# A change to a kernel

A Trainium2 kernel in Tile for eight cores. Each change is traced through the code before it is run; then its result is given, and at the end why.

## The inputs

From the reference program:

~~~python
D_MODEL = 2048
BATCH = 1
SEQ = 256
DEPTH = 1
HEAD_DIM = 128
MOBA_HEADS = 8
MOBA_BLOCK = 256
MOBA_TOPK = 3
DSA_HEADS = 8
IDX_HEADS = 16
IDX_DIM = 64
DSA_TOPK_MAX = 256
D_FF = 4 * D_MODEL
ROPE_THETA = 10000.0
Q_CHUNK = 32
RMS_EPS = 1e-6
MOBA_W = MOBA_HEADS * HEAD_DIM
DSA_W = DSA_HEADS * HEAD_DIM
IN_SIZES = (3 * MOBA_W, 3 * DSA_W, IDX_HEADS * IDX_DIM, IDX_DIM, IDX_HEADS, D_MODEL, D_MODEL)
D_IN = 3 * MOBA_W + 3 * DSA_W + IDX_HEADS * IDX_DIM + IDX_DIM + IDX_HEADS + 2 * D_MODEL
kernel_name = 'hybrid_moba_dsa_gated_block'
_drawn_inputs = setup_float32
def setup_float32(seed: int = 0) -> dict:
    key = jax.random.key(0)
    ks = jax.random.split(key, 16)
    f32 = jnp.float32
    def nrm(k, shape, fan_in, mult=1.0):
        return jax.random.normal(k, shape, f32) * (mult * fan_in ** -0.5)
    def gain(k):
        return 1.0 + 0.02 * jax.random.normal(k, (DEPTH, D_MODEL), f32)
    return {
        'x': jax.random.normal(ks[0], (BATCH, SEQ, D_MODEL), f32),
        'c': jax.random.normal(ks[1], (BATCH, D_MODEL), f32),
        'w_ada': nrm(ks[2], (DEPTH, D_MODEL, 6 * D_MODEL), D_MODEL),
        'b_ada': 0.02 * jax.random.normal(ks[3], (DEPTH, 6 * D_MODEL), f32),
        'g_pre_mix': gain(ks[4]),
        'g_post_mix': gain(ks[5]),
        'w_in': nrm(ks[6], (DEPTH, D_MODEL, D_IN), D_MODEL),
        'w_moba_out': nrm(ks[7], (DEPTH, MOBA_W, D_MODEL), MOBA_W),
        'w_dsa_out': nrm(ks[8], (DEPTH, DSA_W, D_MODEL), DSA_W),
        'w_o': nrm(ks[9], (DEPTH, D_MODEL, D_MODEL), D_MODEL),
        'g_pre_ffn': gain(ks[10]),
        'g_post_ffn': gain(ks[11]),
        'w_ff1': nrm(ks[12], (DEPTH, D_MODEL, D_FF), D_MODEL),
        'w_ff2': nrm(ks[13], (DEPTH, D_FF, D_MODEL), D_FF),
    }
def setup_float32(seed=0):
    import zlib
    import numpy as np
    out = dict(_drawn_inputs(seed))
    spreads = {}
    factors = {'g_post_mix': 5.017, 'g_pre_ffn': 19.365, 'g_post_ffn': 22.533}
    for name, (base, spread) in spreads.items():
        noise = np.random.default_rng([zlib.crc32(name.encode()), seed]).standard_normal(out[name].shape)
        drawn = base * np.exp(spread * noise) if base else spread * noise
        out[name] = __import__('jax').numpy.asarray(drawn.astype(out[name].dtype))
    for name, factor in factors.items():
        out[name] = (out[name] * factor).astype(out[name].dtype)
    return out
def setup_inputs():
    return {k: jnp.asarray(v).astype(jnp.bfloat16) for k, v in setup_float32(0).items()}
~~~

## The kernel

This version passes the check below.

~~~python
import numpy as np
import ml_dtypes
import concourse.bass as bass
from concourse import mybir
SH = ("core_a", "core_b", "hbm")
D = 2048
EPS = 1e-6
NEG = -1.0e30
def input_shard_spec():
    return {
        "w_ada": (None, SH, None),
        "c": (None, SH),
        "w_moba_out": (None, None, SH),
        "w_dsa_out": (None, None, SH),
        "w_o": (None, None, SH),
        "w_ff1": (None, None, SH),
        "w_ff2": (None, SH, None),
    }
def _tables():
    def rope(half):
        inv = np.power(10000.0, -np.arange(half, dtype=np.float32) / np.float32(half)).astype(np.float32)
        ang = np.arange(256, dtype=np.float32)[None, :] * inv[:, None]
        c, s = np.cos(ang), np.sin(ang)
        reps = 128 // half
        return np.tile(c, (reps, 1)), np.tile(s, (reps, 1))
    def perm(dim):
        half = dim // 2
        m = np.zeros((dim, dim), np.float32)
        for i in range(half):
            m[i + half, i] = -1.0
            m[i, i + half] = 1.0
        return m
    cm, sm = rope(64)
    ci, si = rope(32)
    p64 = perm(64)
    permI = np.zeros((128, 128), np.float32)
    permI[:64, :64] = p64
    permI[64:, 64:] = p64
    dupI = np.zeros((128, 128), np.float32)
    dupI[:64, :64] = np.eye(64)
    dupI[:64, 64:] = np.eye(64)
    dupP = np.zeros((128, 128), np.float32)
    dupP[:64, :64] = p64
    dupP[:64, 64:] = p64
    q = np.arange(128)
    t = np.stack([q, q + 128], 1)
    cb = np.where(np.arange(256)[None, None, :] <= t[:, :, None], 0.0, NEG).astype(np.float32)
    sel = np.zeros((128, 2, 32), np.float32)
    for p in range(128):
        for j in range(2):
            sel[p, j, j * 16 + p % 16] = 1.0
    blk = (q[:, None] // 8 == q[None, :] // 8).astype(np.float32) / D
    eye = np.eye(128, dtype=np.float32)
    rope_t = dict(ci=ci, si=si, cm=cm, sm=sm)
    mats = dict(permI=permI, dupI=dupI, dupP=dupP, sel=sel.reshape(128, 64), blk=blk, permM=perm(128),
                cb=cb.reshape(128, 512),
                cbp=cb.reshape(128, 2, 2, 8, 16).transpose(0, 1, 3, 2, 4).reshape(128, 512))
    selc = np.zeros((128, 8, 128), np.float32)
    for c in range(8):
        for p in range(128):
            selc[p, c, (p % 16) * 8 + c] = 1.0
    pidc = np.zeros((8, 128, 84), np.float32)
    for r in range(8):
        pidc[r, 64 + 2 * r, 0] = 1.0
        pidc[r, 64 + 2 * r + 1, 1] = 1.0
        pidc[r, :, 2] = 1.0 if r < 4 else 0.0
        for t16 in range(16):
            pidc[r, r * 16 + t16, 4 + t16] = 1.0
        own = np.concatenate([np.arange(16) + r * 16, np.arange(16) + r * 16 + 128])
        pidc[r, :, 20:52] = ci[:, own]
        pidc[r, :, 52:84] = si[:, own]
    return eye, rope_t, mats, selc.reshape(128, 1024), pidc
def _pack(d):
    off, cur, arrs = {}, 0, []
    for k, v in d.items():
        off[k] = (cur, v.shape[1])
        cur += v.shape[1]
        arrs.append(v)
    return off, np.concatenate(arrs, axis=1)
def kernel(tc, ins, outs):
    with tc.manual_schedule():
        _body(tc, ins, outs)
def _body(tc, ins, outs):
    nc = tc.nc
    f32, bf = mybir.dt.float32, mybir.dt.bfloat16
    A = mybir.ActivationFunctionType
    Op = mybir.AluOpType
    AX = mybir.AxisListType
    GROUP = [list(range(8))]
    sy, ac = nc.sync, nc.scalar
    V, S, G, PE = nc.vector, nc.scalar, nc.gpsimd, nc.tensor
    eye_np, rope_np, mats_np, selc_np, pidc_np = _tables()
    roff, rnp = _pack(rope_np)
    moff, mnp = _pack(mats_np)
    bfn = ml_dtypes.bfloat16
    eye_d = nc.inline_tensor(eye_np.astype(bfn), name="eye_c")
    rope_d = nc.inline_tensor(rnp, name="rope_c")
    mats_d = nc.inline_tensor(mnp.astype(bfn), name="mats_c")
    selc_d = nc.inline_tensor(selc_np.astype(bfn), name="selc_c")
    pidc_d = nc.inline_tensor(pidc_np, name="pidc_c")
    x = ins["x"][0]
    w_ada = ins["w_ada"][0]
    w_in = ins["w_in"][0]
    w_mo, w_do, w_o = ins["w_moba_out"][0], ins["w_dsa_out"][0], ins["w_o"][0]
    w_ff1, w_ff2 = ins["w_ff1"][0], ins["w_ff2"][0]
    out = outs[0][0]
    from contextlib import ExitStack
    with ExitStack() as es:
        P = es.enter_context(tc.sbuf_pool(name="persist", bufs=1))
        W = es.enter_context(tc.sbuf_pool(name="wreg", bufs=1))
        T = es.enter_context(tc.sbuf_pool(name="temp", bufs=2))
        PS = es.enter_context(tc.psum_pool(name="ps", bufs=8))
        def ps(name, shape=(128, 512), dt=f32):
            return PS.tile(list(shape), dt, name=name, tag="bank")
        def wt(name, shape, dt, kb):
            return W.tile(list(shape), dt, name=name, offset=int(kb * 1024))
        def t256(name, n=256):
            return T.tile([128, n], f32, name=name, tag="f256", bufs=8)
        def t512(name):
            return T.tile([128, 2, 256], f32, name=name, tag="f512", bufs=5)
        def pt(name, shape, dt=f32):
            return P.tile(list(shape), dt, name=name)
        def after(dma, inst):
            tc.add_manual_dep(dma.ins, inst.ins.name,
                              mybir.DependencyInfo(mybir.DependencyClass.Sync, mybir.DependencyReason.DATA),
                              reason="keeps the DMA queues short for an exchange")
            return dma
        m1r = pt("m1r", [128, 8, 32])
        m2r = [pt(f"m2r{i}", [128, 8, n]) for i, n in enumerate((32, 16, 16))]
        scr = pt("scr", [128, 2, 256])
        mkr = pt("mkr", [128, 2, 256], bf)
        yall = pt("yall", [128, 2, 8, 256], bf)
        zall = pt("zall", [128, 2, 8, 256], bf)
        oall = yall
        ssr = pt("ssr", [128, 8, 2])
        kall = pt("kall", [128, 8, 2, 32], bf)
        wall = pt("wall", [128, 8, 32])
        yL = pt("yL", [128, 2, 256], bf)
        r2r = pt("r2r", [128, 2])
        frv = zall[:].rearrange("p a r t -> p (a r t)").rearrange("p (c j n) -> p c j n", c=8, j=2)
        ofin = yall[:].rearrange("p a r t -> p (a r t)").rearrange("p (j r f) -> p j r f", j=2, r=8)
        shared = [m1r, *m2r, scr, mkr, yall, zall, ssr, yL, r2r, kall, wall[64:80]]
        warm = pt("warm", [128, 1])
        V.memset(warm[:], 1.0)
        def table(func):
            S.activation(warm[:], warm[:], func)
        eyeb = pt("eyeb", [128, 128], bf)
        vec1 = pt("vec1", [128, 128], bf)
        vec2 = pt("vec2", [34, 128], bf)
        pidc = pt("pidc", [128, 84])
        xnT = wt("xnT", [128, 16, 256], f32, 0)
        xt = wt("xt", [128, 2, 2048], bf, 16)
        wa1 = wt("wa1", [128, 2, 4096], bf, 24)
        wki = wt("wki", [128, 16, 80], bf, 40)
        wqi = wt("wqi", [128, 16, 128], bf, 42.5)
        wkh, wkl = wt("wkh", [128, 16, 80], bf, 46.5), wt("wkl", [128, 16, 80], bf, 49)
        wqh, wql = wt("wqh", [128, 16, 128], bf, 51.5), wt("wql", [128, 16, 128], bf, 55.5)
        wqkv = wt("wqkv", [128, 3, 16, 256], bf, 59.5)
        wg = wt("wg", [128, 2, 16, 256], bf, 83.5)
        for j in range(2):
            sy.dma_start(out=xt[:, j, :], in_=x[j * 128:(j + 1) * 128, :])
        ac.dma_start(out=eyeb[:], in_=eye_d[:, :])
        ac.dma_start(out=vec2[32:34, :], in_=ins["c"][0].rearrange("(n p) -> n p", p=128))
        ac.dma_start(out=vec1[0:96, :], in_=ins["b_ada"][0].rearrange("(n p) -> n p", p=128))
        ac.dma_start(out=vec1[96:112, :], in_=ins["g_pre_mix"][0].rearrange("(n p) -> n p", p=128))
        ac.dma_start(out=vec1[112:128, :], in_=ins["g_post_mix"][0].rearrange("(n p) -> n p", p=128))
        ac.dma_start(out=vec2[0:16, :], in_=ins["g_pre_ffn"][0].rearrange("(n p) -> n p", p=128))
        ac.dma_start(out=vec2[16:32, :], in_=ins["g_post_ffn"][0].rearrange("(n p) -> n p", p=128))
        table(A.Tanh)
        def kview(ap):
            return ap.rearrange("(k p) c -> p k c", p=128)
        def load_ada(dst, c0, n):
            r = []
            for kt in range(2):
                r.append(sy.dma_start(out=dst[:, kt], in_=w_ada[kt * 128:(kt + 1) * 128, c0:c0 + n]))
            return r
        for h in range(2):
            load_ada(wa1[:, :, h * 2048:(h + 1) * 2048], h * 2048, 2048)
        pid = sy.partition_id()
        sy.dma_start(out=pidc[:], in_=pidc_d[bass.ds(pid, 1), :, :].rearrange("o p c -> (o p) c"))
        sy.dma_start(out=wki[:], in_=kview(w_in[:, 7168:7248]))
        def load_wqi(hf):
            return sy.dma_start(out=wqi[:, hf * 8:(hf + 1) * 8],
                                in_=kview(w_in[hf * 1024:(hf + 1) * 1024, bass.ds(6144 + pid * 128, 128)]))
        load_wqi(0)
        cc = es.enter_context(
            tc.collective(replica_groups=GROUP, shared_outs=[s if isinstance(s, bass.AP) else s[:] for s in shared], sems=30)
        )
        sems = list(cc.sems)
        def gather(dst, src, pat, sem=None):
            s = sem if sem is not None else sems.pop(0)
            return s, cc.remote_dma_broadcast_einops(dst, src, remote_sem=s, repeat=pat)
        def a2a(dst, src, pat, sem=None):
            s = sem if sem is not None else sems.pop(0)
            return s, cc.remote_dma_broadcast_einops(dst, src, remote_sem=s, rearrange=pat)
        def rsq(ap):
            V.reciprocal(ap, ap)
            return S.activation(ap, ap, A.Sqrt)
        def sigmoid(dst, src, eng=None):
            S.activation(dst, src, A.Tanh, scale=0.5)
            (eng or V).tensor_scalar(dst, dst, 0.5, 0.5, Op.mult, Op.add)
        eyef = pt("eyef", [128, 128])
        G.tensor_copy(out=eyef[:], in_=eyeb[:])
        ones = pt("ones", [128, 128])
        G.memset(ones[:], 1.0)
        onesd = pt("onesd", [128, 1], bf)
        G.memset(onesd[:], 1.0)
        ones8 = pt("ones8", [8, 128])
        G.memset(ones8[:], 1.0 / D)
        pv = ps("pv", (128, 256), bf)
        PE.transpose(pv[:, 0:128], vec1[:], eyeb[:])
        PE.transpose(pv[:, 128:162], vec2[:], eyeb[0:34, 0:34])
        vec = pt("vec", [128, 162])
        V.tensor_copy(out=vec[:], in_=pv[:, 0:162])
        bada = vec[:, 0:96]
        g_pre, g_post = vec[:, 96:112], vec[:, 112:128]
        g2_pre, g2_post = vec[:, 128:144], vec[:, 144:160]
        ssq = pt("ssq", [128, 2])
        rx = pt("rx", [128, 2])
        dg = pt("dg", [128, 2, 128])
        sqj = wt("sqj", [128, 2048], bf, 46.5)
        S.activation(sqj[:], xt[:, 0, :], A.Square, accum_out=ssq[:, 0:1])
        th = pt("th", [128, 2])
        cs = pt("cs", [128, 2])
        csb = pt("csb", [128, 2, 2], bf)
        sigmoid(th[:], vec[:, 160:162])
        V.tensor_tensor(cs[:], th[:], vec[:, 160:162], Op.mult)
        V.tensor_copy(out=csb[:, :, 0], in_=cs[:])
        V.tensor_tensor(csb[:, :, 1], cs[:], csb[:, :, 0], Op.subtract)
        S.activation(sqj[:], xt[:, 1, :], A.Square, accum_out=ssq[:, 1:2])
        table(A.Sqrt)
        pxs = []
        xT = pt("xT", [128, 16, 256], bf)
        def xpose(g):
            px = ps("px", (128, 4, 256), bf)
            for i in range(4):
                kt = g * 4 + i
                for j in range(2):
                    PE.transpose(px[:, i, j * 128:(j + 1) * 128], xt[:, j, kt * 128:(kt + 1) * 128], eyeb[:])
            pxs.append(px)
        for g in range(4):
            xpose(g)
        def keep_clock(n):
            wm = ps("wm")
            for _ in range(n):
                PE.matmul(wm[:], lhsT=eyeb[:], rhs=xT[:, 0:2, :].rearrange("p a b -> p (a b)"), start=True, stop=True)
        V.tensor_scalar(rx[:], ssq[:], 1.0 / D, EPS, Op.mult, Op.add)
        rsq(rx[:])
        V.tensor_copy(out=xT[:, 0:4, :], in_=pxs[0][:])
        S.copy(out=xT[:, 4:8, :], in_=pxs[1][:])
        def ada_mm(pm, wa, n0, n1):
            for n in range(n0, n1):
                for kt in range(2):
                    PE.matmul(pm[:, n, :], lhsT=wa[:, kt, n * 128:(n + 1) * 128], rhs=csb[:, kt, :],
                              start=kt == 0, stop=kt == 1)
        def ada_red(pm, name):
            m = pt("m" + name, [128, 32])
            return m, V.tensor_reduce(m[:], pm[:], axis=AX.X, op=Op.add)
        def ada_gather(m, dst):
            s, inc = gather(dst[:], m[:], "R p f -> S p R f")
            cc.wait_inc(s, inc, acquire=[dst[:]])
        def ada_sum(src, b, name):
            mod = pt("mod" + name, [128, 32])
            V.tensor_reduce(mod[:], src[:].rearrange("p r n -> p n r"), axis=AX.X, op=Op.add)
            V.tensor_tensor(mod[:, 0:16], mod[:, 0:16], b[0], Op.add)
            V.tensor_tensor(mod[:, 16:32], mod[:, 16:32], b[1], Op.add)
            return mod
        pm1 = ps("pm1", (128, 32, 2))
        ada_mm(pm1, wa1, 0, 16)
        for j in range(2):
            V.tensor_scalar(dg[:, j, :], eyef[:], rx[:, j:j + 1], None, Op.mult)
        prb = ps("prb", (128, 288))
        PE.matmul(prb[:, 0:256], lhsT=ones[:], rhs=dg[:].rearrange("p a b -> p (a b)"), start=True, stop=True)
        rba = pt("rba", [128, 288])
        S.copy(out=rba[:, 0:256], in_=prb[:, 0:256])
        rb, rbo = rba[:, 0:256], rba[:, 256:288]
        rb4 = rb.rearrange("p (o t) -> p o t", o=1).broadcast_to((128, 4, 256))
        def make_xn(g, eng, src=None):
            eng.tensor_tensor(xnT[:, g * 4:g * 4 + 4, :], src[:, g * 4:g * 4 + 4, :] if src is not None else pxs[g][:], rb4, Op.mult)
        for g in (2, 3):
            S.copy(out=xT[:, g * 4:g * 4 + 4, :], in_=pxs[g][:])
        table(A.Exp)
        ada_mm(pm1, wa1, 16, 32)
        m1, m1_done = ada_red(pm1, "1")
        ada_gather(m1, m1r)
        sel16b = pt("sel16b", [128, 16], bf)
        V.tensor_copy(out=sel16b[:], in_=pidc[:, 4:20])
        dgo = pt("dgo", [128, 2, 16])
        for j in range(2):
            V.tensor_scalar(dgo[:, j, :], pidc[:, 4:20], rx[:, j:j + 1], None, Op.mult)
        make_xn(0, V)
        pxo = ps("pxo", (128, 16, 32))
        PE.matmul(prb[:, 256:288], lhsT=ones[:], rhs=dgo[:].rearrange("p a b -> p (a b)"), start=True, stop=True)
        for kt in range(16):
            for j in range(2):
                PE.matmul(pxo[:, kt, j * 16:(j + 1) * 16], lhsT=xt[:, j, kt * 128:(kt + 1) * 128], rhs=sel16b[:],
                          start=True, stop=True)
        V.tensor_copy(out=rbo, in_=prb[:, 256:288])
        kn = wt("kn", [128, 16, 32], f32, 46.5)
        for g in (2, 3):
            G.tensor_tensor(xnT[:, g * 4:g * 4 + 4, :], xT[:, g * 4:g * 4 + 4, :], rb4, Op.mult)
        after(load_wqi(1), m1_done)
        mats = pt("mats", [128, mnp.shape[1]], bf)
        ropet = pt("ropet", [128, rnp.shape[1]])
        sy.dma_start(out=mats[:], in_=mats_d[:, :])
        sy.dma_start(out=ropet[:, 0:512], in_=rope_d[:, 0:512])
        def Mb(k):
            o, n = moff[k]
            return mats[:, o:o + n]
        def Rt(k):
            o, n = roff[k]
            return ropet[:, o:o + n]
        base = sy.snap(pid * 256 + (pid >> 2) * 2048)
        def load_qkv(s):
            r = []
            for hf in range(2):
                r.append(sy.dma_start(out=wqkv[:, s, hf * 8:(hf + 1) * 8],
                                      in_=kview(w_in[hf * 1024:(hf + 1) * 1024, bass.ds(base + s * 1024, 256)])))
            return r
        load_qkv(0)
        load_qkv(1)
        def load_gate(s):
            r = []
            for hf in range(2):
                r.append(sy.dma_start(out=wg[:, s, hf * 8:(hf + 1) * 8],
                         in_=kview(w_in[hf * 1024:(hf + 1) * 1024, bass.ds(7248 + s * 2048 + pid * 256, 256)])))
            return r
        mod1 = ada_sum(m1r, (bada[:, 0:16], bada[:, 16:32]), "1")
        sh1 = mod1[:, 0:16]
        G1 = pt("G1", [128, 16])
        V.scalar_tensor_tensor(G1[:], mod1[:, 16:32], 1.0, g_pre, Op.add, Op.mult)
        sh1h = pt("sh1h", [128, 16, 2], bf)
        V.tensor_copy(out=sh1h[:, :, 0], in_=sh1)
        V.tensor_tensor(sh1h[:, :, 1], sh1, sh1h[:, :, 0], Op.subtract)
        def bc32(ap):
            return ap.rearrange("p (k o) -> p k o", o=1).broadcast_to((128, 16, 32))
        khh, khl = wt("khh", [128, 16, 32], bf, 48.5), wt("khl", [128, 16, 32], bf, 49.5)
        V.tensor_tensor(kn[:], pxo[:], rbo.rearrange("p (o t) -> p o t", o=1).broadcast_to((128, 16, 32)), Op.mult)
        V.tensor_tensor(kn[:], kn[:], bc32(G1[:]), Op.mult)
        V.tensor_tensor(kn[:], kn[:], bc32(sh1), Op.add)
        for kt in range(16):
            S.activation(wqh[:, kt, :], wqi[:, kt, :], A.Copy, scale=G1[:, kt:kt + 1])
            if kt == 4:
                S.copy(out=khh[:], in_=kn[:])
        G.tensor_tensor(khl[:], kn[:], khh[:], Op.subtract)
        for kt in range(16):
            V.scalar_tensor_tensor(wql[:, kt, :], wqi[:, kt, :], G1[:, kt:kt + 1], wqh[:, kt, :],
                                   Op.mult, Op.subtract)
        mf = pt("mf", [128, 3 * 128 + 64 + 128])
        G.tensor_copy(out=mf[:], in_=mats[:, 0:576])
        make_xn(1, G, xT)
        def Mf(k):
            o, n = moff[k]
            return mf[:, o:o + n]
        keep_clock(4)
        pbk = ps("pbk", (128, 2))
        for kt in range(16):
            PE.matmul(pbk[:], lhsT=wqi[:, kt, :], rhs=sh1h[:, kt, :], start=kt == 0, stop=kt == 15)
        pk = ps("pk", (128, 32))
        pq = ps("pq", (128, 256))
        def idx_q(part, k0, k1_):
            for kt in range(k0, k1_):
                PE.matmul(pq[:], lhsT=(wqh, wql)[part][:, kt, :], rhs=xT[:, kt, :],
                          start=part == 0 and kt == 0, stop=part == 1 and kt == 15)
        idx_q(0, 0, 8)
        for part, h_ in enumerate((khh, khl)):
            for kt in range(16):
                PE.matmul(pk[0:80, :], lhsT=wki[:, kt, :], rhs=h_[:, kt, :],
                          start=part == 0 and kt == 0, stop=part == 1 and kt == 15)
        idx_q(1, 0, 8)
        kf = pt("kf", [80, 32])
        S.copy(out=kf[:], in_=pk[0:80, :])
        s, inc = gather(wall[64:80], kf[64:80, :], "R p t -> S p R t")
        cc.wait_inc(s, inc, acquire=[wall[64:80]])
        pkd = ps("pkd", (128, 2, 32))
        PE.matmul(pkd[:, 0, :], lhsT=Mf("dupI")[0:64, :], rhs=kf[0:64, :], start=True, stop=True)
        PE.matmul(pkd[:, 1, :], lhsT=Mf("dupP")[0:64, :], rhs=kf[0:64, :], start=True, stop=True)
        idx_q(0, 8, 16)
        idx_q(1, 8, 16)
        kx = pt("kx", [128, 2, 32], bf)
        k1, k2 = pt("k1", [128, 32]), pt("k2", [128, 32])
        V.tensor_tensor(k1[:], pkd[:, 0, :], pidc[:, 20:52], Op.mult)
        V.tensor_tensor(k2[:], pkd[:, 1, :], pidc[:, 52:84], Op.mult)
        V.tensor_tensor(k1[:], k1[:], k2[:], Op.add)
        V.tensor_copy(out=kx[:, 0, :], in_=k1[:])
        k_done = V.tensor_tensor(kx[:, 1, :], k1[:], kx[:, 0, :], Op.subtract)
        s, inc = gather(kall[:].rearrange("p r a t -> p r (a t)"), kx[:].rearrange("p a t -> p (a t)"), "R p f -> S p R f")
        cc.wait_inc(s, inc, acquire=[kall[:]])
        after(sy.dma_start(out=ropet[:, 512:1024], in_=rope_d[:, 512:1024]), k_done)
        load_qkv(2)
        load_gate(0)
        bkq = pt("bkq", [128, 1])
        V.tensor_reduce(bkq[:], pbk[:], axis=AX.X, op=Op.add)
        hhi = pt("hhi", [128, 16, 256], bf)
        def make_h(k0, k1_):
            for kt in range(k0, k1_):
                if kt % 2 == 1:
                    S.activation(hhi[:, kt, :], xnT[:, kt, :], A.Identity, scale=G1[:, kt:kt + 1], bias=sh1[:, kt:kt + 1])
                else:
                    V.tensor_scalar(hhi[:, kt, :], xnT[:, kt, :], G1[:, kt:kt + 1], sh1[:, kt:kt + 1], Op.mult, Op.add)
        make_h(0, 16)
        pp = [None, None]
        def qk_proj(s_, i, k0=0, k1_=16):
            if i == 0 and k0 == 0:
                pp[s_] = ps("pp", (128, 2, 256))
            for kt in range(k0, k1_):
                PE.matmul(pp[s_][:, i, :], lhsT=wqkv[:, s_, kt, i * 128:(i + 1) * 128], rhs=hhi[:, kt, :],
                          start=kt == 0, stop=kt == 15)
        qk_proj(0, 0, 0, 8)
        qf = pt("qf", [128, 256])
        V.tensor_tensor(qf[:], pq[:], rb, Op.mult)
        V.tensor_scalar(qf[:], qf[:], bkq[:, 0:1], None, Op.add)
        prq = ps("prq", (128, 256))
        PE.matmul(prq[:], lhsT=Mf("permI"), rhs=qf[:], start=True, stop=True)
        qk = [None, None]
        cmb = Rt("cm").rearrange("p (o t) -> p o t", o=1).broadcast_to((128, 2, 256))
        smb = Rt("sm").rearrange("p (o t) -> p o t", o=1).broadcast_to((128, 2, 256))
        def rope_main(s_, pool):
            raw = T.tile([128, 2, 256], bf, name="raw")
            S.copy(out=raw[:], in_=pp[s_][:])
            pr = ps("pr", (128, 2, 256))
            PE.matmul(pr[:].rearrange("p a b -> p (a b)"), lhsT=Mb("permM"), rhs=raw[:].rearrange("p a b -> p (a b)"),
                      start=True, stop=True)
            t1, t2 = t512("t3"), t512("t4")
            res = pt(f"qk{s_}", [128, 2, 256], bf)
            if pool:
                S.copy(out=t1[:], in_=pp[s_][:])
                S.copy(out=t2[:], in_=pr[:])
                G.tensor_tensor(t1[:], t1[:], cmb, Op.mult)
                G.tensor_tensor(t2[:], t2[:], smb, Op.mult)
            else:
                V.tensor_tensor(t1[:], pp[s_][:], cmb, Op.mult)
                V.tensor_tensor(t2[:], pr[:], smb, Op.mult)
            G.tensor_tensor(res[:], t1[:], t2[:], Op.add)
            qk[s_] = res
        qt1, qt2 = t256("qt1"), t256("qt2")
        qhi = pt("qhi", [128, 256], bf)
        qlo = pt("qlo", [128, 256], bf)
        V.tensor_tensor(qt1[:], qf[:], Rt("ci"), Op.mult)
        V.tensor_tensor(qt2[:], prq[:], Rt("si"), Op.mult)
        V.tensor_tensor(qt1[:], qt1[:], qt2[:], Op.add)
        S.copy(out=qhi[:], in_=qt1[:])
        V.tensor_tensor(qlo[:], qt1[:], qhi[:], Op.subtract)
        qk_proj(0, 0, 8, 16)
        pw = ps("pw", (128, 2, 2))
        wn = pt("wn", [128, 2, 8, 16])
        G.tensor_copy(out=wn[64:80], in_=wall[64:80].rearrange("p r (j t) -> p j r t", j=2))
        for j in range(2):
            PE.matmul(pw[:, j, :], lhsT=wn[64:80, j].rearrange("p r t -> p (r t)"), rhs=pidc[64:80, 0:2], start=True, stop=True)
        wsb = pt("wsb", [128, 2, 2])
        V.tensor_copy(out=wsb[:], in_=pw[:])
        sc = wt("sc", [128, 2, 256], f32, 57.5)
        rl = []
        cb = Mb("cb").rearrange("p (j s) -> p j s", j=2)
        cbp = Mb("cbp").rearrange("p (j s) -> p j s", j=2)
        for i in range(2):
            psc = ps("psc", (128, 2, 256))
            lo_, hi_ = i * 64, i * 64 + 64
            for j in range(2):
                tt = slice(j * 128, j * 128 + 128)
                PE.matmul(psc[:, j, :], lhsT=qhi[lo_:hi_, tt], rhs=kall[lo_:hi_, :, 0, :], start=True, stop=False)
                PE.matmul(psc[:, j, :], lhsT=qhi[lo_:hi_, tt], rhs=kall[lo_:hi_, :, 1, :], start=False, stop=False)
                PE.matmul(psc[:, j, :], lhsT=qlo[lo_:hi_, tt], rhs=kall[lo_:hi_, :, 0, :], start=False, stop=True)
            r_ = t512("rl")
            S.activation(r_[:], psc[:], A.Relu)
            rl.append(r_)
            for j in range(2):
                sc_done = V.scalar_tensor_tensor(sc[:, j, :], r_[:, j, :], wsb[:, j, i:i + 1],
                                                 cbp[:, j, :] if i == 0 else sc[:, j, :], Op.mult, Op.add)
        s, inc = a2a(scr[:].rearrange("p j s -> p (j s)"), sc[:].rearrange("p j s -> p (j s)"), "R (S t) s -> S (R t) s")
        cc.wait_inc(s, inc, acquire=[scr[:]])
        qk_proj(0, 1)
        after(load_gate(1)[0], sc_done)
        wa2 = [wt("wa2a", [128, 2, 4096], bf, 32)]
        for h, c0 in enumerate((4096, 8192)):
            load_ada(wa2[0][:, :, h * 2048:(h + 1) * 2048], c0, 2048)
        pst = ps("pst", (32, 256))
        sel = Mf("sel").rearrange("p (j m) -> p j m", j=2)
        for j in range(2):
            PE.matmul(pst[:], lhsT=sel[:, j, :], rhs=scr[:, j, :], start=j == 0, stop=j == 1)
        rope_main(0, True)
        qk_proj(1, 0)
        qk_proj(1, 1)
        sc0 = pt("sc0", [32, 256])
        V.tensor_copy(out=sc0[:].rearrange("p (j r t) -> p r j t", j=2, r=8), in_=pst[:].rearrange("p (r j t) -> p r j t", r=8, j=2))
        cur = sc0
        for it in range(8):
            m8 = T.tile([32, 8], f32, name="m8")
            nxt = T.tile([32, 256], f32, name="wk")
            V.max(out=m8[:], in_=cur[:])
            mr = V.match_replace(out=nxt[:], in_to_replace=m8[:], in_values=cur[:], imm_value=-3.0e38)
            cur = nxt
            if it == 6:
                mr7 = mr
        selm = pt("selm", [32, 256], bf)
        sel_done = V.tensor_tensor(selm[:], cur[:], sc0[:], Op.not_equal)
        s, inc = gather(mkr[:, 0, :], selm[0:16, :], "R t s -> S (R t) s")
        _, inc2 = gather(mkr[:, 1, :], selm[16:32, :], "R t s -> S (R t) s", sem=s)
        cc.wait_inc(s, inc + inc2, acquire=[mkr[:]])
        rope_main(1, False)
        qT, kT = qk
        pvv = ps("pvv", (128, 2, 256))
        for j in range(2):
            for kt in range(16):
                PE.matmul(pvv[:, j, :], lhsT=hhi[:, kt, j * 128:(j + 1) * 128], rhs=wqkv[:, 2, kt, :],
                          start=kt == 0, stop=kt == 15)
        v = wt("v", [128, 2, 256], bf, 55)
        S.copy(out=v[:], in_=pvv[:])
        w1 = wt("w1", [128, 16, 1024], bf, 0)
        def load_w1(h, n=1):
            return sy.dma_start(out=w1[:, h * 2:(h + n) * 2], in_=kview(w_ff1[h * 256:(h + n) * 256, :]))
        after(load_w1(0), mr7)
        wout, wo = wt("wout", [128, 16, 256], bf, 59.5), wt("wo", [128, 16, 256], bf, 67.5)
        sy.dma_start(out=wout[:, 0:8], in_=kview(w_mo))
        sy.dma_start(out=wout[:, 8:16], in_=kview(w_do))
        sy.dma_start(out=wo[:], in_=kview(w_o))
        wa2b = [wt("wa2b0", [128, 2, 2048], bf, 75.5)]
        xL = pt("xL", [128, 2, 256], bf)
        xo = x.rearrange("(j s t) (c n) -> s (t c) j n", j=2, s=8, c=8)
        gate = []
        pgs = [None, None]
        def gate_proj(s_, m, k0=0, k1_=16):
            if m == 0 and k0 == 0:
                pgs[s_] = ps("pg", (128, 2, 256))
            for kt in range(k0, k1_):
                PE.matmul(pgs[s_][:, m, :], lhsT=wg[:, s_, kt, m * 128:(m + 1) * 128], rhs=hhi[:, kt, :],
                          start=kt == 0, stop=kt == 15)
            if m == 1 and k1_ == 16:
                gt_ = wt(f"gate{s_}", [128, 2, 256], f32, 48 + 2 * s_)
                sigmoid(gt_[:], pgs[s_][:], G)
                gate.append(gt_)
        scale = 128.0 ** -0.5
        gate_proj(0, 0)
        madd = wt("madd", [128, 2, 256], bf, 52)
        mtmp = t512("mtmp")
        V.tensor_scalar(mtmp[:], mkr[:], pidc[:, 2:3], 1.0, Op.max, Op.subtract)
        V.scalar_tensor_tensor(madd[:], mtmp[:], -NEG, cb, Op.mult, Op.add)
        units = [(i, j) for i in range(2) for j in range(2)]
        psS, st = {}, {}
        for i, j in units:
            n = 128 * (j + 1)
            p_ = ps("psS", (128, n))
            PE.matmul(p_[:], lhsT=qT[:, i, j * 128:(j + 1) * 128], rhs=kT[:, i, 0:n], start=True, stop=False)
            PE.matmul(p_[:], lhsT=eyeb[:], rhs=madd[:, j, 0:n], start=False, stop=True)
            psS[i, j] = p_
        pex, sums, pbs = {}, {}, {}
        for i, j in units:
            n = 128 * (j + 1)
            mx = T.tile([128, 1], f32, name="mx", bufs=4)
            V.tensor_reduce(mx[:], psS[i, j][:], axis=AX.X, op=Op.max)
            V.tensor_scalar(mx[:], mx[:], -scale, None, Op.mult)
            pr_, sm_ = t256("pexp", n), T.tile([128, 1], f32, name="sum", bufs=4)
            S.activation(pr_[:], psS[i, j][:], A.Exp, scale=scale, bias=mx[:], accum_out=sm_[:])
            pex[i, j], sums[i, j] = pr_, sm_
        def softmax_norm(i, j):
            pb_ = T.tile([128, 128 * (j + 1)], bf, name=f"pb{j}", bufs=2)
            V.reciprocal(sums[i, j][:], sums[i, j][:])
            V.tensor_scalar(pb_[:], pex[i, j][:], sums[i, j][:], None, Op.mult)
            pbs[i, j] = pb_
        for i, j in units[:3]:
            softmax_norm(i, j)
        gate_proj(0, 1)
        yT = pt("yT", [128, 2, 256], bf)
        y_done = None
        for i in range(2):
            PT = wt(f"PT{i}", [128, 384], bf, 53 + 0.75 * i)
            ppt = ps("ppt", (128, 384), bf)
            PE.transpose(ppt[:, 0:128], pbs[i, 0][:], eyeb[:])
            PE.transpose(ppt[:, 128:256], pbs[i, 1][:, 0:128], eyeb[:])
            PE.transpose(ppt[:, 256:384], pbs[i, 1][:, 128:256], eyeb[:])
            V.tensor_copy(out=PT[:], in_=ppt[:])
            if i == 0:
                softmax_norm(1, 1)
            gate_proj(1, 0, 4 * i, 4 * i + 4)
            po = ps("po", (128, 256))
            PE.matmul(po[:], lhsT=v[:, 0, i * 128:(i + 1) * 128], rhs=PT[:, 0:256], start=True, stop=False)
            PE.matmul(po[:, 128:256], lhsT=v[:, 1, i * 128:(i + 1) * 128], rhs=PT[:, 256:384], start=False, stop=True)
            y_done = S.copy(out=yT[:, i, :], in_=po[:])
            s, inc = gather(yall[:, i], yT[:, i, :], "R p t -> S p R t")
            cc.wait_inc(s, inc, acquire=[yall[:, i]])
        gate_proj(1, 0, 8, 16)
        gate_proj(1, 1)
        sg = gate
        table(A.Sqrt)
        after(load_w1(1), y_done)
        sh2_loads = load_ada(wa2b[0], 6144, 2048)
        zT = pt("zT", [128, 2, 256], bf)
        pab = [ps("pab", (128, 2, 256)) for _ in range(2)]
        z_done = None
        for m in range(2):
            for i in range(2):
                for br in range(2):
                    for r in range(4):
                        PE.matmul(pab[m][:, br, :], lhsT=wout[:, br * 8 + r * 2 + i, m * 128:(m + 1) * 128],
                                  rhs=yall[:, i, br * 4 + r, :], start=i == 0 and br == 0 and r == 0,
                                  stop=i == 1 and br == 1 and r == 3)
        for m in range(2):
            z1, z2 = t256("z1"), t256("z2")
            V.tensor_tensor(z1[:], pab[m][:, 0, :], sg[0][:, m, :], Op.mult)
            V.tensor_tensor(z2[:], pab[m][:, 1, :], sg[1][:, m, :], Op.mult)
            z_done = V.tensor_tensor(zT[:, m, :], z1[:], z2[:], Op.add)
            s, inc = gather(zall[:, m], zT[:, m, :], "R p t -> S p R t")
            cc.wait_inc(s, inc, acquire=[zall[:, m]])
        after(sh2_loads[1], z_done)
        sy.dma_start(out=xL[:], in_=xo[bass.ds(pid, 1)].rearrange("o p j n -> (o p) j n"))
        def ada3(h, pm=None):
            if pm is None:
                pm = ps("pm3", (128, 16, 2))
                ada_mm(pm, wa2b[h], 0, 16)
            m = pt(f"m3{h}", [128, 16])
            V.tensor_reduce(m[:], pm[:], axis=AX.X, op=Op.add)
            ada_gather(m, m2r[1 + h])
        def mod3(h, dst):
            V.tensor_reduce(dst[:], m2r[1 + h][:].rearrange("p r n -> p n r"), axis=AX.X, op=Op.add)
            V.tensor_tensor(dst[:], dst[:], bada[:, 48 + 32 * h:64 + 32 * h], Op.add)
        pm2 = ps("pm2", (128, 32, 2))
        ada_mm(pm2, wa2[0], 0, 32)
        m2, _ = ada_red(pm2, "2")
        ada_gather(m2, m2r[0])
        wa2b.append(wt("wa2b1", [128, 2, 2048], bf, 32))
        keep_clock(1)
        mod2 = ada_sum(m2r[0], (bada[:, 32:48], bada[:, 64:80]), "2")
        A1, G2, AG2 = pt("A1", [128, 16]), pt("G2", [128, 16]), pt("AG2", [128, 16])
        V.tensor_tensor(A1[:], mod2[:, 0:16], g_post, Op.mult)
        V.scalar_tensor_tensor(G2[:], mod2[:, 16:32], 1.0, g2_pre, Op.add, Op.mult)
        V.tensor_tensor(AG2[:], A1[:], G2[:], Op.mult)
        xG = xT
        def make_xg(k0, k1_):
            for kt in range(k0, k1_):
                V.tensor_scalar(xG[:, kt, :], xT[:, kt, :], G2[:, kt:kt + 1], None, Op.mult)
        yo = pt("yo", [128, 2, 256], bf)
        sq2 = pt("sq2", [128, 2, 256], bf)
        pss = ps("pss", (128, 2))
        poo = [ps("poo", (128, 256)) for _ in range(2)]
        for hf in range(2):
            for n in range(2):
                for r in range(8):
                    PE.matmul(poo[n][:], lhsT=wo[:, r * 2 + hf, n * 128:(n + 1) * 128], rhs=zall[:, hf, r, :],
                              start=hf == 0 and r == 0, stop=hf == 1 and r == 7)
        def send_yo(n):
            s, inc = gather(oall[:, n], yo[:, n, :], "R p t -> S p R t")
            cc.wait_inc(s, inc, acquire=[oall[:, n]])
        def sum_sq(n):
            for j in range(2):
                PE.matmul(pss[:, j:j + 1], lhsT=sq2[:, n, j * 128:(j + 1) * 128], rhs=onesd[:], start=n == 0 and j == 0, stop=n == 1 and j == 1)
        pm30 = ps("pm3", (128, 16, 2))
        V.tensor_copy(out=yo[:, 0, :], in_=poo[0][:])
        S.activation(sq2[:, 0, :], poo[0][:], A.Square)
        S.activation(sq2[:, 1, :], poo[1][:], A.Square)
        sum_sq(0)
        ada_mm(pm30, wa2b[0], 0, 8)
        sum_sq(1)
        ada_mm(pm30, wa2b[0], 8, 16)
        ss1 = pt("ss1", [128, 2])
        V.tensor_copy(out=ss1[:], in_=pss[:])
        s, inc = gather(ssr[:], ss1[:], "R p t -> S p R t")
        cc.wait_inc(s, inc, acquire=[ssr[:]])
        V.tensor_copy(out=yo[:, 1, :], in_=poo[1][:])
        send_yo(0)
        send_yo(1)
        for kt in range(4):
            S.activation(xG[:, kt, :], xT[:, kt, :], A.Copy, scale=G2[:, kt:kt + 1])
        def row_w(a_):
            r = []
            for hh in range(2):
                lw = T.tile([128, 16, 8], f32, name="lw", bufs=4)
                V.tensor_copy(out=lw[:], in_=a_[:].rearrange("p (o c h) -> p h o c", h=2, o=1)[:, hh].broadcast_to((128, 16, 8)))
                r.append(lw)
            return r
        def row_bc(lws, nm):
            pa = ps("pa", (128, 256))
            for hh, lw in enumerate(lws):
                PE.matmul(pa[:, hh * 128:(hh + 1) * 128], lhsT=lw[:].rearrange("p t c -> p (t c)"), rhs=eyef[:], start=True, stop=True)
            al = wt(nm, [128, 256], f32, 44 if nm == "A1L" else 45)
            S.copy(out=al[:], in_=pa[:])
            return al
        A1w = row_w(A1)
        make_xg(4, 6)
        r1 = pt("r1", [128, 2])
        V.tensor_reduce(r1[:], ssr[:].rearrange("p r j -> p j r"), axis=AX.X, op=Op.add)
        V.tensor_scalar(r1[:], r1[:], 1.0 / D, EPS, Op.mult, Op.add)
        rsq(r1[:])
        ada3(0, pm30)
        A1L = row_bc(A1w, "A1L")
        pyt = ps("pyt", (128, 2, 256), bf)
        for n in range(2):
            for j in range(2):
                PE.transpose(pyt[:, j, n * 128:(n + 1) * 128], yo[:, n, j * 128:(j + 1) * 128], eyeb[:])
        yr = pt("yr", [128, 2, 256], bf)
        yr_done = S.copy(out=yr[:], in_=pyt[:])
        s, inc = a2a(yL[:].rearrange("p j n -> p (j n)"), yr[:].rearrange("p j n -> p (j n)"), "R (S t) n -> S (t R) n")
        cc.wait_inc(s, inc, acquire=[yL[:]])
        after(load_w1(2, 2), yr_done)
        load_w1(4, 2)
        load_w1(6, 2)
        dg1 = wt("dg1", [128, 2, 128], f32, 42)
        for j in range(2):
            V.tensor_scalar(dg1[:, j, :], eyef[:], r1[:, j:j + 1], None, Op.mult)
        keep_clock(2)
        pr1 = ps("pr1", (128, 256))
        PE.matmul(pr1[:], lhsT=ones[:], rhs=dg1[:].rearrange("p a b -> p (a b)"), start=True, stop=True)
        r1b = wt("r1b", [128, 256], f32, 46)
        keep_clock(2)
        sh2, A2, sh2b = pt("sh2", [128, 16]), pt("A2", [128, 16]), pt("sh2b", [128, 16], bf)
        pb1 = ps("pb1", (128, 8))
        def b1_part(k0, k1_):
            for kt in range(k0, k1_):
                for m in range(8):
                    PE.matmul(pb1[:, m:m + 1], lhsT=w1[:, kt, m * 128:(m + 1) * 128], rhs=sh2b[:, kt:kt + 1],
                              start=kt == 0 and m == 0, stop=kt == 15 and m == 7)
        w2s = [wt(f"w2{i}", [128, 4, 2048], bf, 60 + 16 * i) for i in range(2)]
        def load_w2(ch, q):
            return sy.dma_start(out=w2s[q][:, :, ch * 512:(ch + 1) * 512],
                                in_=kview(w_ff2[q * 512:(q + 1) * 512, ch * 512:(ch + 1) * 512]))
            load_w2(ch, 0)
            load_w2(ch, 1)
        def row_sq(src, nm):
            s2 = pt(nm + "s", [128, 2])
            for j in range(2):
                jk = T.tile([128, 256], bf, name="jk")
                S.activation(jk[:], src[:, j, :], A.Square, accum_out=s2[:, j:j + 1])
            pb = ps("p" + nm, (128, 2))
            return pb, s2
        def row_mm(pb, s2):
            PE.matmul(pb[:], lhsT=Mf("blk"), rhs=s2[:], start=True, stop=True)
        def row_fin(dst, pb):
            V.tensor_scalar(dst[:], pb[:], EPS, None, Op.add)
            return rsq(dst[:])
        u = wt("u", [128, 16, 256], bf, 48)
        pf = [ps("pf", (128, 2, 256)) for _ in range(4)]
        order = [(kt % 2, kt // 2) for kt in range(16)]
        rL, r2 = pt("rL", [128, 2]), pt("r2", [128, 2])
        x1 = wt("x1", [128, 2, 256], f32, 40)
        dg2 = wt("dg2", [128, 2, 128], f32, 43)
        pb2 = s22 = None
        def u_a(q):
            n, r = order[q]
            t1 = t256("ut")
            V.scalar_tensor_tensor(t1[:], oall[:, n, r, :], AG2[:, q:q + 1], (pr1 if q < 2 else r1b)[:], Op.mult, Op.mult)
            return t1
        uts = [u_a(0)]
        S.copy(out=r1b[:], in_=pr1[:])
        pbL, sL = row_sq(yL, "rL1")
        for q in range(16):
            kt = q
            if 0 < q < 15:
                uts.append(u_a(q + 1))
            ut = uts.pop(0)
            V.tensor_tensor(u[:, kt, :], ut[:], xG[:, kt, :], Op.add)
            if q == 0:
                uts.append(u_a(1))
            if q + 6 < 16:
                make_xg(q + 6, q + 7)
            if q == 4:
                mod3(0, sh2)
                V.tensor_copy(out=sh2b[:], in_=sh2[:])
            if q < 12:
                for m in range(8):
                    PE.matmul(pf[m // 2][:, m % 2, :], lhsT=w1[:, kt, m * 128:(m + 1) * 128], rhs=u[:, kt, :],
                              start=q == 0 and m % 2 == 0, stop=False)
                if q >= 6:
                    b1_part(2 * q - 12, 2 * q - 10)
            if q == 1:
                row_mm(pbL, sL)
            if q == 3:
                row_fin(rL, pbL)
            if q == 3:
                for j in range(2):
                    S.activation(x1[:, j, :], yL[:, j, :], A.Copy, scale=rL[:, j:j + 1])
                    G.tensor_tensor(x1[:, j, :], x1[:, j, :], A1L[:], Op.mult)
                    G.tensor_tensor(x1[:, j, :], x1[:, j, :], xL[:, j, :], Op.add)
                pb2, s22 = row_sq(x1, "rL2")
            if q == 7:
                row_mm(pb2, s22)
            if q == 9:
                r2_done = row_fin(r2, pb2)
                s, inc = gather(r2r[:], r2[::8, :], "R t j -> S (R t) j")
                cc.wait_inc(s, inc, acquire=[r2r[:]])
        after(load_w2(0, 0), r2_done)
        load_w2(0, 1)
        load_ada(wa2b[1], 10240, 2048)
        for ch in range(1, 4):
            load_w2(ch, 0)
            load_w2(ch, 1)
        selc = pt("selc", [128, 8, 128], bf)
        sy.dma_start(out=selc[:].rearrange("p c m -> p (c m)"), in_=selc_d[:, :])
        for j in range(2):
            V.tensor_scalar(dg2[:, j, :], eyef[:], r2r[:, j:j + 1], None, Op.mult)
        b1 = pt("b1", [128, 8])
        pr2 = ps("pr2", (128, 256))
        PE.matmul(pr2[:], lhsT=ones[:], rhs=dg2[:].rearrange("p a b -> p (a b)"), start=True, stop=True)
        r2b = wt("r2b", [128, 256], f32, 47)
        S.copy(out=r2b[:], in_=pr2[:])
        for m in range(8):
            if m == 1:
                b1_part(12, 16)
                S.copy(out=b1[:], in_=pb1[:])
            for q, (n, r) in enumerate(order[12:]):
                kt = r * 2 + n
                PE.matmul(pf[m // 2][:, m % 2, :], lhsT=w1[:, kt, m * 128:(m + 1) * 128], rhs=u[:, kt, :],
                          start=False, stop=q == 3 and m % 2 == 1)
        act = wt("act", [128, 8, 256], bf, 56)
        prev = None
        for m in range(9):
            if m < 8:
                t1 = t256("ft")
                t2 = T.tile([128, 256], bf, name="fr", bufs=3)
                V.tensor_tensor(t1[:], pf[m // 2][:, m % 2, :], r2b[:], Op.mult)
                S.activation(t2[:], t1[:], A.Relu, bias=b1[:, m:m + 1])
            if m > 0:
                V.tensor_tensor(act[:, m - 1, :], prev[:], prev[:], Op.mult)
            prev = t2
        def fsum(pF, j, c):
            PE.matmul(pF[:], lhsT=selc[:, c, :], rhs=frv[:, c, j, :], start=c == 0, stop=c == 7)
        oo = out.rearrange("(j r t) (c n) -> j (t c) r n", j=2, r=8, c=8)
        def finish(j, pF):
            jk = T.tile([128, 256], bf, name="jk")
            s2 = pt(f"s2F{j}", [128, 1])
            S.activation(jk[:], pF[:], A.Square, accum_out=s2[:])
            return s2
        def finish_mm(s2):
            pb = ps("pb3", (128, 1))
            PE.matmul(pb[:], lhsT=Mf("blk"), rhs=s2[:], start=True, stop=True)
            return pb
        def finish_send(j, pF, pb):
            rF, fa = pt(f"rF{j}", [128, 1]), t256("fa")
            row_fin(rF, pb)
            V.tensor_tensor(fa[:], pF[:], A2L[:], Op.mult)
            of = pt(f"of{j}", [128, 256], bf)
            V.scalar_tensor_tensor(of[:], fa[:], rF[:], x1[:, j, :], Op.mult, Op.add)
            s, inc = gather(ofin[:, j], of[:], "R p f -> S p R f")
            cc.wait_inc(s, inc, acquire=[ofin[:, j]])
        def finish_out(j):
            return sy.dma_start(out=oo[j], in_=ofin[:, j])
        pFs = [None, None]
        for j in range(2):
            for ch in range(4):
                pf2 = ps("pf2", (128, 512))
                for kt in range(8):
                    PE.matmul(pf2[:], lhsT=act[:, kt, j * 128:(j + 1) * 128], rhs=w2s[kt // 4][:, kt % 4, ch * 512:(ch + 1) * 512],
                              start=kt == 0, stop=kt == 7)
                if j == 1 and ch == 1:
                    pb = finish_mm(s2)
                if j == 0 and ch == 0:
                    ada3(1)
                if j == 0 and ch == 2:
                    mod3(1, A2)
                    V.tensor_tensor(A2[:], A2[:], g2_post, Op.mult)
                    A2w = row_w(A2)
                fs = T.tile([128, 2, 256], bf, name="fs", bufs=3)
                S.copy(out=fs[:, 0, :], in_=pf2[:, 0:256])
                fs_done = V.tensor_copy(out=fs[:, 1, :], in_=pf2[:, 256:512])
                s, inc = a2a(frv[:, ch * 2:ch * 2 + 2, j, :], fs[:], "R (S t) c n -> S (R t) c n")
                cc.wait_inc(s, inc, acquire=[frv[:, ch * 2:ch * 2 + 2, j]])
                if j == 0 and ch == 3:
                    A2L = row_bc(A2w, "A2L")
                if j == 1 and ch == 0:
                    for c in range(4, 8):
                        fsum(pFs[0], 0, c)
                    s2 = finish(0, pFs[0])
                if j == 1 and ch == 1:
                    finish_send(0, pFs[0], pb)
                if j == 1 and ch == 3:
                    after(finish_out(0), fs_done)
                if ch == 2:
                    pFs[j] = ps("pF", (128, 256))
                if ch >= 2:
                    for c in range(ch * 2 - 4, ch * 2 - 2):
                        fsum(pFs[j], j, c)
        for c in range(4, 8):
            fsum(pFs[1], 1, c)
        s2 = finish(1, pFs[1])
        finish_send(1, pFs[1], finish_mm(s2))
        finish_out(1)
~~~

## The check

Each version is built for the chip and then run in the instruction-level simulator with its race detector on. The run must end, and the outputs must be finite and agree with the reference within bounds. A version can fail by a data race, a semaphore race, a deadlock, NaN or inf, wrong values, a read of memory that it has not written, or a refusal by the build. The simulator fills memory that was never written with NaN and refuses most reads of bytes that still belong to an earlier tile. Tile gives a tile its slot at its first write; tiles of one tag take their slots in the order in which the code first writes them, while other ready work may be reordered; a deadlock over slots is found when the kernel is built.

## Change 1, to the kernel above

~~~diff
--- before.py
+++ after.py
@@ -148,7 +148,7 @@
         vec1 = pt("vec1", [128, 128], bf)
         vec2 = pt("vec2", [34, 128], bf)
         pidc = pt("pidc", [128, 84])
-        xnT = wt("xnT", [128, 16, 256], f32, 0)
+        xnT = wt("xnT", [128, 16, 256], bf, 0)
         xt = wt("xt", [128, 2, 2048], bf, 16)
         wa1 = wt("wa1", [128, 2, 4096], bf, 24)
         wki = wt("wki", [128, 16, 80], bf, 40)
@@ -343,30 +343,28 @@
             if kt == 4:
                 S.copy(out=khh[:], in_=kn[:])
         G.tensor_tensor(khl[:], kn[:], khh[:], Op.subtract)
+        mf = pt("mf", [128, 3 * 128 + 64 + 128])
+        G.tensor_copy(out=mf[:], in_=mats[:, 0:576])
         for kt in range(16):
             V.scalar_tensor_tensor(wql[:, kt, :], wqi[:, kt, :], G1[:, kt:kt + 1], wqh[:, kt, :],
                                    Op.mult, Op.subtract)
-        mf = pt("mf", [128, 3 * 128 + 64 + 128])
-        G.tensor_copy(out=mf[:], in_=mats[:, 0:576])
         make_xn(1, G, xT)
         def Mf(k):
             o, n = moff[k]
             return mf[:, o:o + n]
-        keep_clock(4)
-        pbk = ps("pbk", (128, 2))
-        for kt in range(16):
-            PE.matmul(pbk[:], lhsT=wqi[:, kt, :], rhs=sh1h[:, kt, :], start=kt == 0, stop=kt == 15)
+        keep_clock(5)
         pk = ps("pk", (128, 32))
         pq = ps("pq", (128, 256))
         def idx_q(part, k0, k1_):
             for kt in range(k0, k1_):
                 PE.matmul(pq[:], lhsT=(wqh, wql)[part][:, kt, :], rhs=xT[:, kt, :],
                           start=part == 0 and kt == 0, stop=part == 1 and kt == 15)
-        idx_q(0, 0, 8)
+        idx_q(0, 0, 12)
         for part, h_ in enumerate((khh, khl)):
             for kt in range(16):
                 PE.matmul(pk[0:80, :], lhsT=wki[:, kt, :], rhs=h_[:, kt, :],
                           start=part == 0 and kt == 0, stop=part == 1 and kt == 15)
+        idx_q(0, 12, 16)
         idx_q(1, 0, 8)
         kf = pt("kf", [80, 32])
         S.copy(out=kf[:], in_=pk[0:80, :])
@@ -375,8 +373,10 @@
         pkd = ps("pkd", (128, 2, 32))
         PE.matmul(pkd[:, 0, :], lhsT=Mf("dupI")[0:64, :], rhs=kf[0:64, :], start=True, stop=True)
         PE.matmul(pkd[:, 1, :], lhsT=Mf("dupP")[0:64, :], rhs=kf[0:64, :], start=True, stop=True)
-        idx_q(0, 8, 16)
         idx_q(1, 8, 16)
+        pbk = ps("pbk", (128, 2))
+        for kt in range(16):
+            PE.matmul(pbk[:], lhsT=wqi[:, kt, :], rhs=sh1h[:, kt, :], start=kt == 0, stop=kt == 15)
         kx = pt("kx", [128, 2, 32], bf)
         k1, k2 = pt("k1", [128, 32]), pt("k2", [128, 32])
         V.tensor_tensor(k1[:], pkd[:, 0, :], pidc[:, 20:52], Op.mult)
@@ -394,24 +394,27 @@
         hhi = pt("hhi", [128, 16, 256], bf)
         def make_h(k0, k1_):
             for kt in range(k0, k1_):
-                if kt % 2 == 1:
+                if kt % 3 == 2:
                     S.activation(hhi[:, kt, :], xnT[:, kt, :], A.Identity, scale=G1[:, kt:kt + 1], bias=sh1[:, kt:kt + 1])
                 else:
                     V.tensor_scalar(hhi[:, kt, :], xnT[:, kt, :], G1[:, kt:kt + 1], sh1[:, kt:kt + 1], Op.mult, Op.add)
-        make_h(0, 16)
+        make_h(0, 4)
         pp = [None, None]
+        hord = [0, 1, 2, 3, *range(8, 16), 4, 5, 6, 7]
         def qk_proj(s_, i, k0=0, k1_=16):
             if i == 0 and k0 == 0:
                 pp[s_] = ps("pp", (128, 2, 256))
-            for kt in range(k0, k1_):
+            for q in range(k0, k1_):
+                kt = hord[q]
                 PE.matmul(pp[s_][:, i, :], lhsT=wqkv[:, s_, kt, i * 128:(i + 1) * 128], rhs=hhi[:, kt, :],
-                          start=kt == 0, stop=kt == 15)
-        qk_proj(0, 0, 0, 8)
+                          start=q == 0, stop=q == 15)
         qf = pt("qf", [128, 256])
         V.tensor_tensor(qf[:], pq[:], rb, Op.mult)
         V.tensor_scalar(qf[:], qf[:], bkq[:, 0:1], None, Op.add)
+        make_h(8, 10)
         prq = ps("prq", (128, 256))
         PE.matmul(prq[:], lhsT=Mf("permI"), rhs=qf[:], start=True, stop=True)
+        qk_proj(0, 0, 0, 10)
         qk = [None, None]
         cmb = Rt("cm").rearrange("p (o t) -> p o t", o=1).broadcast_to((128, 2, 256))
         smb = Rt("sm").rearrange("p (o t) -> p o t", o=1).broadcast_to((128, 2, 256))
@@ -440,8 +443,9 @@
         V.tensor_tensor(qt2[:], prq[:], Rt("si"), Op.mult)
         V.tensor_tensor(qt1[:], qt1[:], qt2[:], Op.add)
         S.copy(out=qhi[:], in_=qt1[:])
+        make_h(10, 16)
+        make_h(4, 8)
         V.tensor_tensor(qlo[:], qt1[:], qhi[:], Op.subtract)
-        qk_proj(0, 0, 8, 16)
         pw = ps("pw", (128, 2, 2))
         wn = pt("wn", [128, 2, 8, 16])
         G.tensor_copy(out=wn[64:80], in_=wall[64:80].rearrange("p r (j t) -> p j r t", j=2))
@@ -469,6 +473,7 @@
                                                  cbp[:, j, :] if i == 0 else sc[:, j, :], Op.mult, Op.add)
         s, inc = a2a(scr[:].rearrange("p j s -> p (j s)"), sc[:].rearrange("p j s -> p (j s)"), "R (S t) s -> S (R t) s")
         cc.wait_inc(s, inc, acquire=[scr[:]])
+        qk_proj(0, 0, 10, 16)
         qk_proj(0, 1)
         after(load_gate(1)[0], sc_done)
         wa2 = [wt("wa2a", [128, 2, 4096], bf, 32)]
@@ -490,7 +495,7 @@
             V.max(out=m8[:], in_=cur[:])
             mr = V.match_replace(out=nxt[:], in_to_replace=m8[:], in_values=cur[:], imm_value=-3.0e38)
             cur = nxt
-            if it == 6:
+            if it == 7:
                 mr7 = mr
         selm = pt("selm", [32, 256], bf)
         sel_done = V.tensor_tensor(selm[:], cur[:], sc0[:], Op.not_equal)
~~~

### Trace

1. The diff, in order.
 - `xnT` changes from f32 to bf16 at offset 0.
 - `mf` and its copy on G move ahead of the `wql` loop.
 - `keep_clock(4)` becomes 5. `pbk` and its 16 matmuls move behind the last `idx_q`.
 - `idx_q` is re-cut to (0,0,12), (0,12,16), (1,0,8), (1,8,16); this touches `pq`, tag "bank".
 - `make_h` sends `kt % 3 == 2` to ScalarE. `make_h(0, 16)` becomes (0,4), (8,10), (10,16), (4,8) at four places.
 - `qk_proj` walks `hord`. Its first part becomes (0,0,0,10), placed after the `prq` matmul, and its second becomes (0,0,10,16), placed after the score exchange.
 - `mr7` is taken at `it == 7`.

2. `xnT` in bf16. Its bytes fall from 16*256*4 = 16384 to 8192 per partition, so it covers 0 to 8 KiB, and `xt` still starts at 16 KiB. Are the writers legal? `make_xn(0, V)` reads `pxs[0]` from PSUM and `rb4` from SBUF, which is one PSUM tensor input, as the Trainium skill's PSUM page allows. Groups 1, 2 and 3 go through G with both inputs in SBUF, `xT` and `rb4`. All 16 slices are written before the first `make_h`. The result gains one more bf16 rounding ahead of another bf16 rounding into `hhi`, a small error. `w1` at offset 0 is loaded later, after the `xnT` reads in program order. This closes.

3. `mf` on G. `mats` is loaded well before, and `mf` is read first by the `pkd` matmuls, which come later. On G the order is `khl`, `mf`, `make_xn(1)`; `khl` needs only `kn` and `khh`, and the `khh` copy is on S inside the `wqh` loop. No ring of waits appears.

4. `pq` accumulation. The order is part 0 kt 0..11, the `pk` group in its own bank, part 0 kt 12..15, part 1 kt 0..7, the `pkd` pair, part 1 kt 8..15. Start is set only at part 0 kt 0, and stop only at part 1 kt 15, which is the last matmul. Each of the 32 products is added once. Could another group's start clear `pq`? `pk` and `pkd` are separate tiles of tag "bank", each in its own bank, so no.

5. `pbk` moved. It reads `wqi` and `sh1h`, both written earlier, and `bkq`'s reduce on V follows it. `wa2a` at 32 to 48 KiB later overwrites the `wqi` bytes at 42.5, after these reads in program order. The tag order is now wm, pk, pq, pkd, pbk, prq, pp, pw, psc. Does a slot wait close a cycle? The eight earlier tiles are pv, four px, pm1, prb and pxo, all read out before this region by V and S work that does not depend on the new tiles. `prq` needs `qf`, hence `pq` and `bkq`, both reached without `pp`. No cycle is seen.

6. `make_h` calls in order, by engine.
 - `make_h(0, 4)`: kt 0, 1, 3 on V, kt 2 on S.
 - `make_h(8, 10)`: kt 8 on S (8 % 3 = 2), kt 9 on V.
 - `make_h(10, 16)`: 11 and 14 on S, the others on V.
 - `make_h(4, 8)`: 5 on S, the others on V.
 All 16 slices are covered once, and each operand form is one the kernel writes with SBUF inputs and an SBUF output.

7. `hord` is `[0, 1, 2, 3, *range(8, 16), 4, 5, 6, 7]`, which has 4 + 8 + 4 = 16 entries, each kt once. Start falls on q = 0 and stop on q = 15 (kt = 7). As a permutation of the contraction it keeps the sum, and weight and activation use the same kt. The index 10 in `qk_proj(0, 0, 0, 10)` now counts positions in `hord`, not kt values.

8. Question: are the slices read by `qk_proj(0, 0, 0, 10)` written by then? By hand:
 - q = 0..3 give kt = 0, 1, 2, 3, written by `make_h(0, 4)`.
 - q = 4 and 5 give kt = 8 and 9, written by `make_h(8, 10)`.
 - q = 6 gives kt = 10, q = 7 gives 11, q = 8 gives 12, q = 9 gives 13.
 Only six slices have been written at this place. The line that writes 10 to 13, `make_h(10, 16)`, stands further down, after `S.copy(out=qhi[:], in_=qt1[:])`. Between the call and that line the only instructions are those of the `qt1`, `qt2`, `qhi` work.

9. Could another writer cover `hhi[:, 10:14, :]`? `hhi` comes from `pt("hhi", [128, 16, 256], bf)`, under its own name in the persistent pool, made just above `make_h`. No memset, DMA or copy writes it; only `make_h` does. Could the dependency tracking hold the matmuls until the later writes? Dependencies follow the order in which accesses are traced: the matmul is traced first, so the later `make_h` writes wait for it as writes after a read, and nothing makes the matmul wait for them. The race detector therefore sees an ordered pair, but in the wrong order.

10. Consequence: four of the first ten matmuls into `pp[0][:, 0, :]` stream 4*256 columns of `hhi` that the kernel has not written. `pp[0]` would carry unwritten contents into the `rope_main(0, True)` result and so into the attention scores. This is certain on every schedule, since program order fixes it.

11. Remaining places. `qk_proj(0, 0, 10, 16)` reads kt 14, 15, 4, 5, 6, 7 after both late `make_h` calls, so it is sound. `qk_proj(0, 1)`, `pvv` and `gate_proj` come later still, with all slices written. `mr7` at `it == 7` is assigned in the last of eight trips and used by `after(load_w1(0), mr7)`, a later wait on the same V chain. Neither adds a fault.

12. Weighing: the casts, the `pbk` move, the `pq` re-cut and the slot order all close. The one fault is the call that stops at position 10 of `hord` where only six slices exist. It reads memory never written, ahead of any arithmetic on its result; the NaN fill would spread only after that read. The forecast is a failure by a read of unwritten memory, with NaN as its nearest alternative name.

Verdict before the run: it reads memory that it has not written, or goes out of bounds (chance of passing: 3 in 100).

### Result

The version read memory that it had not written, or went out of bounds.

~~~text
concourse.bass_interp.WorkerFailure: Worker process crashed during simulation: 1 (exit code 1), 2 (exit code 1), 3 (exit code 1), 4 (exit code 1), 5 (exit code 1), 6 (exit code 1), 7 (exit code 1), 8 (exit code 1)
Worker 1 raised RuntimeError: Attempt to read data for sbuf tensor hhi_525 (id: 64) accessed memory that's uninitialized
(The other workers' errors are in this exception's `raised`, and on stderr.)
~~~

## Trying a fix

Step 8 of the trace found it: the message's `hhi_525` is `hhi`, whose slices 10 to 13 `qk_proj(0, 0, 0, 10)` reads before `make_h(10, 16)`. The first part must end at position 6 of `hord`, and the second must start there.

~~~diff
--- before.py
+++ after.py
@@ -415,5 +415,5 @@
         prq = ps("prq", (128, 256))
         PE.matmul(prq[:], lhsT=Mf("permI"), rhs=qf[:], start=True, stop=True)
-        qk_proj(0, 0, 0, 10)
+        qk_proj(0, 0, 0, 6)
         qk = [None, None]
         cmb = Rt("cm").rearrange("p (o t) -> p o t", o=1).broadcast_to((128, 2, 256))
@@ -474,5 +474,5 @@
         s, inc = a2a(scr[:].rearrange("p j s -> p (j s)"), sc[:].rearrange("p j s -> p (j s)"), "R (S t) s -> S (R t) s")
         cc.wait_inc(s, inc, acquire=[scr[:]])
-        qk_proj(0, 0, 10, 16)
+        qk_proj(0, 0, 6, 16)
         qk_proj(0, 1)
         after(load_gate(1)[0], sc_done)
~~~

The first part now reads slices 0, 1, 2, 3, 8 and 9, all written. The second reads the other ten after both late `make_h` calls. The 6 + 10 matmuls keep one start and one stop, and `pp[0]` keeps its bank and its place in the tag order. The remaining risk is a fault that the first hid: the extra rounding of `xnT` to bf16. It looks small. Chance of passing: 87 in 100.

The patched version passed the check.

The run confirms that both parts of `qk_proj(0, 0, ...)` now read written slices, though the patched version was not run on a chip. The patch cures the fault. It gives up the early place of four matmuls, kt 10 to 13, which now follow the score matmuls. A separate `qk_proj(0, 0, 6, 10)` below `make_h(4, 8)`, with the last part left at `qk_proj(0, 0, 10, 16)`, could also serve (not run). The forecast's rounding worry did not come true.

## Why change 1 failed

The rule that decides comes from the code and the message: a read sees only writes traced ahead of it, and a later write to the same bytes waits for the read. Before the change, `make_h(0, 16)` stood above every `qk_proj`. A chip would be harmed too: by the code order the matmuls would multiply leftover SBUF bytes into `pp[0]`, giving wrong scores (not run).

The trace in hindsight. The forecast was right. Step 8 decided it by expanding `hord` for ten positions against the two `make_h` calls above; step 9 excluded another writer.

Step 5 is false in "The tag order is now wm, pk, pq": that is the order of the `ps()` calls, while a slot is given at the first write, and `idx_q(0, 0, 12)` writes `pq` before the first `pk` matmul, so the order begins wm, pq, pk. The forecast does not turn on it.

Step 9 asserted the order of dependencies without a page. The message bears out its first half, that nothing made the matmul wait for the later `make_h` writes; it does not show that those writes wait for the read. That change 1 was built and reached the simulator settles step 5's doubt about slots, and the patched version's pass shows the other edits sound together as far as the simulator goes; no run tested them one by one.

To carry over. When a loop's index becomes a position in an order list and its producer is split into pieces, expand the list for each consumer call and check that every slice it names is written by a producer call above it.
